# Scratch slots in the Vector engine's S5 discretisation chain (angle reduction and reciprocal of the squared modulus)

A Trainium2 kernel in raw Bass, reviewed for correctness before it was run.

## The reference

~~~python
import math
import jax, jax.numpy as jnp
from jax import lax
import numpy as np
D_MODEL = 1024
BATCH = 1
SEQ = 512
DEPTH = 1
D_SSM = 512
SSM_GROUP = 16
N_SSM_GROUPS = D_SSM // SSM_GROUP
SSM_STATE = 64
D_ATTN = 512
HEAD_DIM = 64
N_HEADS = D_ATTN // HEAD_DIM
D_MIX = D_SSM + D_ATTN
D_IN = D_SSM + 3 * D_ATTN
MOBA_BLOCK = 256
MOBA_TOPK = 3
Q_CHUNK = 32
N_BUCKETS = 32
MAX_DISTANCE = 128
N_MEM = 256
X_HEADS = 4
X_HEAD_DIM = 128
D_X = X_HEADS * X_HEAD_DIM
D_FF = 2816
CONV_W = 3
EPS = 1e-6
NEG = -1e30
kernel_name = 'hybrid_s5_moba_memxattn_convffn'
def rms_norm(x, g):
    xf = x.astype(jnp.float32)
    y = xf * lax.rsqrt(jnp.mean(xf * xf, axis=-1, keepdims=True) + EPS)
    return (y * g.astype(jnp.float32)).astype(x.dtype)
def t5_bucket(dist):
    n = jnp.maximum(dist, 0)
    max_exact = N_BUCKETS // 2
    nf = jnp.maximum(n, max_exact).astype(jnp.float32)
    large = max_exact + (jnp.log(nf / max_exact) / math.log(MAX_DISTANCE / max_exact)
                         * (N_BUCKETS - max_exact)).astype(jnp.int32)
    large = jnp.minimum(large, N_BUCKETS - 1)
    return jnp.where(n < max_exact, n, large)
def s5_mixer(u, lam_re, lam_im, log_step, b_re, b_im, c_re, c_im, d_skip, w_glu, b_glu):
    bsz, t = u.shape[0], u.shape[1]
    f32 = jnp.float32
    dt_ = u.dtype
    a_re = jnp.minimum(lam_re.astype(f32), -1e-4)
    a_im = lam_im.astype(f32)
    step = jnp.exp(log_step.astype(f32))[:, None]
    mag = jnp.exp(step * a_re)
    ab_re = mag * jnp.cos(step * a_im)
    ab_im = mag * jnp.sin(step * a_im)
    den = a_re * a_re + a_im * a_im
    p = ab_re - 1.0
    f_re = (p * a_re + ab_im * a_im) / den
    f_im = (ab_im * a_re - p * a_im) / den
    bb_re = f_re[..., None] * b_re - f_im[..., None] * b_im
    bb_im = f_re[..., None] * b_im + f_im[..., None] * b_re
    ug = u.reshape(bsz, t, N_SSM_GROUPS, SSM_GROUP)
    bu_re = jnp.einsum('btgc,gnc->btgn', ug, bb_re.astype(dt_))
    bu_im = jnp.einsum('btgc,gnc->btgn', ug, bb_im.astype(dt_))
    a_re_t = jnp.broadcast_to(ab_re.astype(dt_), (1, t) + ab_re.shape)
    a_im_t = jnp.broadcast_to(ab_im.astype(dt_), (1, t) + ab_im.shape)
    def combine(e1, e2):
        a1r, a1i, b1r, b1i = e1
        a2r, a2i, b2r, b2i = e2
        return (a2r * a1r - a2i * a1i,
                a2r * a1i + a2i * a1r,
                a2r * b1r - a2i * b1i + b2r,
                a2r * b1i + a2i * b1r + b2i)
    _, _, s_re, s_im = lax.associative_scan(combine, (a_re_t, a_im_t, bu_re, bu_im), axis=1)
    y = (jnp.einsum('gcn,btgn->btgc', c_re.astype(dt_), s_re)
         - jnp.einsum('gcn,btgn->btgc', c_im.astype(dt_), s_im))
    y = y.reshape(bsz, t, D_SSM) + d_skip * u
    y = jax.nn.gelu(y)
    return y * jax.nn.sigmoid(y @ w_glu + b_glu)
def moba_attention(q, k, v, rel_bias):
    bsz, t = q.shape[0], q.shape[1]
    f32 = jnp.float32
    nb = -(-t // MOBA_BLOCK)
    t_pad = nb * MOBA_BLOCK
    pad = ((0, 0), (0, t_pad - t), (0, 0), (0, 0))
    qp = jnp.pad(q, pad).transpose(0, 2, 1, 3)
    kb = jnp.pad(k, pad).transpose(0, 2, 1, 3).reshape(bsz, N_HEADS, nb, MOBA_BLOCK, HEAD_DIM)
    vb = jnp.pad(v, pad).transpose(0, 2, 1, 3).reshape(bsz, N_HEADS, nb, MOBA_BLOCK, HEAD_DIM)
    k_mean = jnp.mean(kb.astype(f32), axis=3).astype(q.dtype)
    top_k = min(MOBA_TOPK, nb)
    bias_t = rel_bias.T
    scale = HEAD_DIM ** -0.5
    b_ix = jnp.arange(bsz)[:, None, None, None]
    h_ix = jnp.arange(N_HEADS)[None, :, None, None]
    h_ix5 = h_ix[..., None]
    blk_ar = jnp.arange(MOBA_BLOCK, dtype=jnp.int32)
    blocks = jnp.arange(nb, dtype=jnp.int32)
    def chunk(c):
        q0 = c * Q_CHUNK
        own = q0 // MOBA_BLOCK
        qc = lax.dynamic_slice_in_dim(qp, q0, Q_CHUNK, axis=2)
        qpos = q0 + jnp.arange(Q_CHUNK, dtype=jnp.int32)
        gate = jnp.einsum('bhqd,bhnd->bhqn', qc, k_mean).astype(f32)
        gate = jnp.where(blocks < own, gate, -jnp.inf)
        gval, gidx = lax.top_k(gate, top_k)
        sel_ok = jnp.isfinite(gval)
        ks = kb[b_ix, h_ix, gidx]
        vs = vb[b_ix, h_ix, gidx]
        kpos_sel = gidx[..., None] * MOBA_BLOCK + blk_ar
        s_sel = jnp.einsum('bhqd,bhqskd->bhqsk', qc, ks).astype(f32) * scale
        s_sel = s_sel + bias_t[h_ix5, t5_bucket(qpos[:, None, None] - kpos_sel)].astype(f32)
        s_sel = jnp.where(sel_ok[..., None], s_sel, NEG)
        k_own = lax.dynamic_index_in_dim(kb, own, axis=2, keepdims=False)
        v_own = lax.dynamic_index_in_dim(vb, own, axis=2, keepdims=False)
        dist_own = qpos[:, None] - (own * MOBA_BLOCK + blk_ar)[None, :]
        s_own = jnp.einsum('bhqd,bhkd->bhqk', qc, k_own).astype(f32) * scale
        s_own = s_own + bias_t[:, t5_bucket(dist_own)].astype(f32)
        s_own = jnp.where(dist_own >= 0, s_own, NEG)
        logits = jnp.concatenate(
            [s_sel.reshape(bsz, N_HEADS, Q_CHUNK, top_k * MOBA_BLOCK), s_own], axis=-1)
        prob = jax.nn.softmax(logits, axis=-1).astype(v.dtype)
        p_sel = prob[..., :top_k * MOBA_BLOCK].reshape(bsz, N_HEADS, Q_CHUNK, top_k, MOBA_BLOCK)
        p_own = prob[..., top_k * MOBA_BLOCK:]
        return (jnp.einsum('bhqsk,bhqskd->bhqd', p_sel, vs)
                + jnp.einsum('bhqk,bhkd->bhqd', p_own, v_own))
    outs = lax.map(chunk, jnp.arange(t_pad // Q_CHUNK, dtype=jnp.int32))
    out = outs.transpose(1, 0, 3, 2, 4).reshape(bsz, t_pad, D_ATTN)
    return out[:, :t]
def memory_cross_attention(h, mem_n, w_q, w_kv, w_o, qn, kn):
    bsz, t = h.shape[0], h.shape[1]
    m = mem_n.shape[1]
    q = rms_norm((h @ w_q).reshape(bsz, t, X_HEADS, X_HEAD_DIM), qn)
    kv = mem_n @ w_kv
    k = rms_norm(kv[..., :D_X].reshape(bsz, m, X_HEADS, X_HEAD_DIM), kn)
    v = kv[..., D_X:].reshape(bsz, m, X_HEADS, X_HEAD_DIM)
    s = jnp.einsum('bqhd,bmhd->bhqm', q, k).astype(jnp.float32) * (X_HEAD_DIM ** -0.5)
    prob = jax.nn.softmax(s, axis=-1).astype(v.dtype)
    o = jnp.einsum('bhqm,bmhd->bqhd', prob, v).reshape(bsz, t, D_X)
    return o @ w_o
def conv_ffn(h, w_up, conv_w, conv_b, w_down):
    up = h @ w_up
    upc = lax.conv_general_dilated(
        up, conv_w.astype(up.dtype), window_strides=(1,), padding=[(CONV_W - 1, 0)],
        dimension_numbers=('NWC', 'WIO', 'NWC'), feature_group_count=2 * D_FF) + conv_b
    gate, val = upc[..., :D_FF], upc[..., D_FF:]
    return (jax.nn.silu(gate) * val) @ w_down
def setup_inputs(seed: int = 0) -> dict:
    key = jax.random.key(seed)
    ks = jax.random.split(key, 40)
    f32 = jnp.float32
    L = DEPTH
    def nrm(k, shape, scale):
        return jax.random.normal(k, shape, f32) * scale
    def gain(k, shape):
        return 1.0 + 0.02 * jax.random.normal(k, shape, f32)
    G, N, C = N_SSM_GROUPS, SSM_STATE, SSM_GROUP
    return {
        'x': nrm(ks[0], (BATCH, SEQ, D_MODEL), 1.0),
        'mem': nrm(ks[1], (BATCH, N_MEM, D_MODEL), 1.0),
        'norm_mix': gain(ks[2], (L, D_MODEL)),
        'w_in': nrm(ks[3], (L, D_MODEL, D_IN), D_MODEL ** -0.5),
        'attn_qn': gain(ks[4], (L, HEAD_DIM)),
        'attn_kn': gain(ks[5], (L, HEAD_DIM)),
        'ssm_lam_re': -0.5 + 0.01 * jax.random.normal(ks[6], (L, G, N), f32),
        'ssm_lam_im': jnp.pi * jnp.arange(N, dtype=f32) + 0.01 * jax.random.normal(ks[7], (L, G, N), f32),
        'ssm_log_step': jax.random.uniform(ks[8], (L, G), f32, minval=math.log(1e-3), maxval=math.log(1e-1)),
        'ssm_b_re': nrm(ks[9], (L, G, N, C), (2 * C) ** -0.5),
        'ssm_b_im': nrm(ks[10], (L, G, N, C), (2 * C) ** -0.5),
        'ssm_c_re': nrm(ks[11], (L, G, C, N), (2 * N) ** -0.5),
        'ssm_c_im': nrm(ks[12], (L, G, C, N), (2 * N) ** -0.5),
        'ssm_d': nrm(ks[13], (L, D_SSM), 0.5),
        'ssm_w_glu': nrm(ks[14], (L, D_SSM, D_SSM), D_SSM ** -0.5),
        'ssm_b_glu': nrm(ks[15], (L, D_SSM), 0.01),
        'gnorm_ssm': gain(ks[16], (L, D_SSM)),
        'gnorm_attn': gain(ks[17], (L, D_ATTN)),
        'w_out': nrm(ks[18], (L, D_MIX, D_MODEL), D_MIX ** -0.5),
        'rel_bias': nrm(ks[19], (N_BUCKETS, N_HEADS), 0.5),
        'norm_xattn': gain(ks[20], (L, D_MODEL)),
        'norm_mem': gain(ks[21], (L, D_MODEL)),
        'x_wq': nrm(ks[22], (L, D_MODEL, D_X), D_MODEL ** -0.5),
        'x_wkv': nrm(ks[23], (L, D_MODEL, 2 * D_X), D_MODEL ** -0.5),
        'x_wo': nrm(ks[24], (L, D_X, D_MODEL), D_X ** -0.5),
        'x_qn': gain(ks[25], (L, X_HEAD_DIM)),
        'x_kn': gain(ks[26], (L, X_HEAD_DIM)),
        'norm_ffn': gain(ks[27], (L, D_MODEL)),
        'ffn_w_up': nrm(ks[28], (L, D_MODEL, 2 * D_FF), D_MODEL ** -0.5),
        'ffn_conv_w': nrm(ks[29], (L, CONV_W, 1, 2 * D_FF), CONV_W ** -0.5),
        'ffn_conv_b': nrm(ks[30], (L, 2 * D_FF), 0.01),
        'ffn_w_down': nrm(ks[31], (L, D_FF, D_MODEL), D_FF ** -0.5),
    }
def reference(x, mem, norm_mix, w_in, attn_qn, attn_kn, ssm_lam_re, ssm_lam_im, ssm_log_step,
              ssm_b_re, ssm_b_im, ssm_c_re, ssm_c_im, ssm_d, ssm_w_glu, ssm_b_glu,
              gnorm_ssm, gnorm_attn, w_out, rel_bias, norm_xattn, norm_mem, x_wq, x_wkv, x_wo,
              x_qn, x_kn, norm_ffn, ffn_w_up, ffn_conv_w, ffn_conv_b, ffn_w_down):
    bsz, t = x.shape[0], x.shape[1]
    h = x
    for l in range(DEPTH):
        hn = rms_norm(h, norm_mix[l])
        proj = hn @ w_in[l]
        u_ssm = proj[..., :D_SSM]
        q = proj[..., D_SSM:D_SSM + D_ATTN].reshape(bsz, t, N_HEADS, HEAD_DIM)
        k = proj[..., D_SSM + D_ATTN:D_SSM + 2 * D_ATTN].reshape(bsz, t, N_HEADS, HEAD_DIM)
        v = proj[..., D_SSM + 2 * D_ATTN:].reshape(bsz, t, N_HEADS, HEAD_DIM)
        q = rms_norm(q, attn_qn[l])
        k = rms_norm(k, attn_kn[l])
        y_ssm = s5_mixer(u_ssm, ssm_lam_re[l], ssm_lam_im[l], ssm_log_step[l], ssm_b_re[l],
                         ssm_b_im[l], ssm_c_re[l], ssm_c_im[l], ssm_d[l], ssm_w_glu[l], ssm_b_glu[l])
        y_att = moba_attention(q, k, v, rel_bias)
        mixed = jnp.concatenate([rms_norm(y_ssm, gnorm_ssm[l]), rms_norm(y_att, gnorm_attn[l])], axis=-1)
        h = h + mixed @ w_out[l]
        h = h + memory_cross_attention(rms_norm(h, norm_xattn[l]), rms_norm(mem, norm_mem[l]),
                                       x_wq[l], x_wkv[l], x_wo[l], x_qn[l], x_kn[l])
        h = h + conv_ffn(rms_norm(h, norm_ffn[l]), ffn_w_up[l], ffn_conv_w[l], ffn_conv_b[l], ffn_w_down[l])
    return h
_drawn_inputs = setup_inputs
def setup_inputs(seed=0):
    import zlib
    import numpy as np
    out = dict(_drawn_inputs(seed))
    spreads = {}
    factors = {'attn_qn': 5.674,
     'attn_kn': 4.923,
     'ssm_lam_re': 64.0,
     'ssm_b_glu': 8.0,
     'gnorm_ssm': 5.247,
     'gnorm_attn': 5.437,
     'norm_xattn': 8.0,
     'norm_mem': 8.0,
     'x_qn': 8.0,
     'x_kn': 8.0,
     'norm_ffn': 5.36,
     'ffn_conv_b': 23.117}
    for name, (base, spread) in spreads.items():
        noise = np.random.default_rng([zlib.crc32(name.encode()), seed]).standard_normal(out[name].shape)
        drawn = base * np.exp(spread * noise) if base else spread * noise
        out[name] = __import__('jax').numpy.asarray(drawn.astype(out[name].dtype))
    for name, factor in factors.items():
        out[name] = (out[name] * factor).astype(out[name].dtype)
    return out
~~~

## The kernel before

This version failed with a data race:

~~~text
RaceCondition: Single-core race (core 0)
WRITE(sp) without proper synchronization with prior op READ(sp) which is DVE instruction #18, but this WRITE is only synchronized with DVE instructions through #17.
Prior Instruction I-1598 : DVE TensorScalarPtr wait:S[dve_step]>=10 out=[dt.float32@sp_set+144:[[384, 128], [1, 16]]] in=[dt.float32@sp_set+208:[[384, 128], [1, 16]], -1, 1.5707963267948966] op0=AluOpType.mult reverse0=False op1=AluOpType.add reverse1=False apply_transpose=False is_tensor_scalar_addr=False is_scalar_tensor_tensor=False is_tensor_tensor_scan=False negate_second_output=False  update:S[ang_ready]++1
Current Instruction I-1600 : DVE TensorTensor out=[dt.float32@sp_set+208:[[384, 128], [1, 16]]] in=[dt.float32@lam_set+16:[[56, 128], [1, 16]], dt.float32@lam_set+16:[[56, 128], [1, 16]]] op=AluOpType.mult  update:S[dve_step]++1
~~~

Parts that the change does not touch are left out, as marked.

~~~python
import math
from contextlib import ExitStack
import numpy as np
import concourse.bass as bass
from concourse import mybir
T = 512
TT = T // 128
D = 1024
KD = D // 128
DS = 512
G, CG, NS = 32, 16, 64
GP = G // 2
H, HD = 8, 64
M = 256
MT = M // 128
XH, XD = 4, 128
DF = 2816
FT = DF // 128
EPS = 1e-6
NEG = -1e30
NB, MAXD = 32, 128
L = 8
NC = T // L
QG = 8
NQ = G // QG
QP = QG // 2
GAINS = [("norm_xattn", 8), ("norm_mem", 8), ("norm_ffn", 8), ("gnorm_ssm", 4),
         ("gnorm_attn", 4), ("ssm_d", 4), ("ssm_b_glu", 4), ("x_qn", 1), ("x_kn", 1),
         ("attn_qn", 1), ("attn_kn", 1)]
N_GAIN = len(GAINS) + 2
COL = {}
# ... lines 32 to 35 left out
NG = _at
U_SSM, U_Q, U_K, U_V, U_MK, U_GLU = 0, 4, 8, 12, 16, 20
U_MV, U_OUT, U_XQ, U_XO, U_UP, U_DOWN = 22, 26, 34, 38, 42, 86
U_OA = U_OUT + 4
U_END = U_DOWN + FT
MK_AT = [0, 2, 4, 6]
GLU_AT = [8, 9, 10, 11]
MV_AT = [12, 14, 16, 19]
SOUT_AT = [23, 23, 24, 24, 25, 25, 26, 26, 27, 27, 28, 28, 29, 30, 31, 31]
XO_AT = [4, 5, 6, 8]
SPLIT_AT = {2: 20, 4: 21, 6: 22, 8: 23, 11: 24, 13: 25, 15: 26, 17: 27, 19: 28, 21: 29, 30: 30, 31: 31}
YA_AT = [13, 23, 26]
# ... lines 48 to 61 left out
def layer(nc, A, out):
    f32, f32r = mybir.dt.float32, mybir.dt.float32r
    ALU, ACT, AX = mybir.AluOpType, mybir.ActivationFunctionType, mybir.AxisListType
    scr_u = nc.dram_tensor("scr_u", (DS, L, NC), f32).ap()
    scr_y = nc.dram_tensor("scr_y", (NQ, 128, QG, NC), f32).ap()
    scr_t = nc.dram_tensor("scr_t", (H * 384,), f32).ap()
    scr_b = nc.dram_tensor("scr_b", (128 * H * 384,), f32).ap()
    ctx = ExitStack()
    with ctx:
        def sb(name, shape, dt=f32):
            return ctx.enter_context(nc.sbuf_tensor(name, shape, dt))
        def sem(name):
            return ctx.enter_context(nc.semaphore(name))
# ... lines 75 to 79 left out
        ones = sb("ones", [128, 1])
        lsrow = sb("lsrow", [GP, 2])
        relb = sb("relb", [NB + 1, H])
        gcol = sb("gcol", [128, NG])
        ccol = sb("ccol", [128, 4, 2 * FT])
        lam = sb("lam", [128, 3 * GP + KD])
        sp = sb("sp", [128, 24, GP])
        pw = sb("pw", [128, 2, GP, L + 1])
        nmx = sb("nmx", [128, 48])
        lsum = sb("lsum", [128, 48])
# ... lines 90 to 94 left out
        F = sb("F", [128, 4096 + 12416 + 2048 + 2048 + 2048 + 4096])
        def region(at, *dims):
# ... lines 97 to 101 left out
            return v.rearrange(f"p ({' '.join(names)}) -> p {' '.join(names)}",
                               **{k: d for k, d in zip(names, dims)})
        ph = region(0, 2, GP, NC)
        w1 = region(2048, 2, 2, 512)
        w1_turns = region(2048, 2, GP, NC)
        bias = region(0, H, 512)
        R0 = 4096
# ... lines 109 to 117 left out
        yb = region(R0 + 10112, 512)
        bmat = region(R0 + 10112, 2, GP, CG)
        yst = region(R0 + 10624, 512)
        cmat = region(R0 + 11136, 3, GP, CG)
        bb = region(R0 + 11904, 2, GP, CG)
        pbuf = region(R0, 2, 512)
        ptb = region(R0 + 1024, 2, 512)
# ... lines 125 to 134 left out
        crow = region(R0 + 8064, 2, 128)[0:88]
        prow = region(R0 + 8320, 3, 128)[0:GP]
        qk = region(R1 + 2048, TT, 512)
        sg = region(R1 + 2048, 4, 512)
# ... lines 139 to 152 left out
        pb = [ctx.enter_context(nc.psum_tensor(f"pb{i}", [128, 512], f32)) for i in range(8)]
# ... lines 154 to 192 left out
        XO_BANK, W_BANK = (0, 2, 1, 7), (0, 1, 2, 0, 3, 1, 2, 3)
# ... lines 194 to 197 left out
        def plan():
            use(4, "lam")
            for b in range(4):
                use(b, f"xa{b}")
# ... lines 202 to 256 left out
        DONE = {m: f"u{m}" for m in range(4)}
# ... lines 258 to 401 left out
        EV = [("x", TT, D), ("mem", MT, D), ("q", TT * H, HD), ("k", TT * H, HD), ("mk", MT * XH, XD),
              ("ss", TT, DS), ("ya", TT, DS), ("x2", TT, D)]
        EV += [(f"qx{t}", XH, XD) for t in range(TT)] + [(f"x3{t}", 1, D) for t in range(TT)]
        EVN = {n: i for i, (n, _, _) in enumerate(EV)}
# ... lines 406 to 541 left out
        def _(pool):
# ... lines 543 to 547 left out
            def mul(o, a, b):
                return nc.gpsimd.tensor_tensor(o, a, b, ALU.mult)
            def cmul(o_re, o_im, a_re, a_im, b_re, b_im, t1, t2, sign=ALU.add):
                mul(t1, a_re, b_re)
                link(mul(t2, a_im, b_im))
# ... lines 553 to 569 left out
            def powers(tab, top):
                m = 1
                while m < top:
                    k = min(m, top - m)
                    t1, t2 = view(ptmp[:, 0, :], GP, k), view(ptmp[:, 1, :], GP, k)
                    b = [tab[:, i, :, m:m + 1].to_broadcast([128, GP, k]) for i in range(2)]
                    link(cmul(tab[:, 0, :, m + 1:m + 1 + k], tab[:, 1, :, m + 1:m + 1 + k],
                              tab[:, 0, :, 1:1 + k], tab[:, 1, :, 1:1 + k], b[0], b[1], t1, t2))
# ... lines 578 to 580 left out
            c = lambda i: sp[:, i, :]
            ab_re, ab_im, a_im = pw[:, 0, :, 1], pw[:, 1, :, 1], lam[:, GP:2 * GP]
            pool.wait_ge(ones_ok, 1)
            pool.wait_ge(den_ready, 1)
            pool.wait_ge(sin_ready, 1)
            mul(ab_re, c(5), c(10))
            link(mul(ab_im, c(5), c(8)))
            link(sub(c(14), ab_re, ones[:, 0:1].to_broadcast([128, GP])))
            mul(c(15), c(14), c(11))
            mul(c(16), ab_im, a_im)
            mul(c(17), ab_im, c(11))
            link(mul(c(18), c(14), a_im))
            nc.gpsimd.tensor_tensor(c(15), c(15), c(16), ALU.add)
            link(sub(c(17), c(17), c(18)))
            mul(c(0), c(15), c(12))
            link(mul(c(1), c(17), c(12)))
            pool.wait_ge(b_in, 32)
            t1, t2 = view(ptmp[:, 0, :], GP, CG), view(ptmp[:, 1, :], GP, CG)
            fb = [sp[:, i, :].unsqueeze(2).to_broadcast([128, GP, CG]) for i in (0, 1)]
            link(cmul(bb[:, 0], bb[:, 1], fb[0], fb[1], bmat[:, 0], bmat[:, 1], t1, t2))
            powers(pw, L)
# ... lines 602 to 641 left out
            for i in range(EVN["mk"], len(EV)):
                name, w, _ = EV[i]
                if name == "ss":
                    pool.wait_ge(ysq_ready, 4)
                    nc.gpsimd.tensor_tensor(sg[:, 0, :], sg[:, 0, :], sg[:, 1, :], ALU.add)
                    link(nc.gpsimd.tensor_tensor(sg[:, 2, :], sg[:, 2, :], sg[:, 3, :], ALU.add))
                    nc.gpsimd.tensor_tensor(to_tokens(sg[:, 1, :]), sg[:, 0, :].rearrange("p (i k) -> p i k", i=L),
                                            sg[:, 2, :].rearrange("p (i k) -> p i k", i=L), ALU.add)\
                        .then_inc(ysum_ready, 1)
                pool.wait_ge(ms_ready, i + 1)
                nc.gpsimd.tensor_tensor(ev(rs, name), ev(ms, name), mhalf[:, 0:w], ALU.pow).then_inc(pow_ready, 1)
        @block.scalar
        def _(act):
# ... lines 655 to 668 left out
            def x_half_hi(half):
                for d in range(KD):
                    p = read(act, f"x{'ac'[half]}{d // 2}")
                    A_(xs[:, 0, d, half * 256:half * 256 + 256], p[:, d % 2 * 256:d % 2 * 256 + 256], ACT.Copy,
                       scale=lam[:, 3 * GP + d:3 * GP + d + 1]).then_inc(act_hi, 1)
            lam_rows = [A[n][0].rearrange("(a b) n -> a (b n)", b=2) for n in ("ssm_lam_re", "ssm_lam_im")]
            act.dma_start(prow[:, 0, :], lam_rows[0]).then_inc(par_in, 16)
            act.dma_start(prow[:, 1, :], lam_rows[1]).then_inc(par_in, 16)
            act.dma_start(lsrow[:, :], A["ssm_log_step"][0].rearrange("(a b) -> a b", b=2)).then_inc(par_in, 16)
            act.dma_start(nrow[:, :], A["norm_mix"][0].rearrange("(a n) -> a n", n=128)).then_inc(par_in, 16)
            after_drain(act, "lam")
            A_(sp[:, 2, :], lam[:, 2 * GP:3 * GP], ACT.Exp).then_inc(stp_ready, 1)
            x_half_hi(0)
            split_hi(act, 0)
# ... lines 683 to 844 left out
                    A_(sg[:, c, :], uT[:, c, :], ACT.Square).then_inc(ysq_ready, 1)
                if s in YA_AT:
                    ya_square(YA_AT.index(s))
                if s - 1 in YA_AT:
                    ya_hi(YA_AT.index(s - 1))
                if s == 20:
                    evac("mv0", xv[:, 0, :])
                    evac("mv1", xv[:, 1, :])
                if s == 22:
                    for i in range(2):
                        drained(A_(kxT[:, 2 * i:2 * i + 2, :].rearrange("p h m -> p (h m)"), read(act, f"kx{i}")[:, :],
                                   ACT.Copy, scale=gcol[:, COL["x_kn"]:COL["x_kn"] + 1]), f"kx{i}")
                if s in (16, 17):
                    for c in (2 * (s - 16), 2 * (s - 16) + 1):
                        act.wait_ge(y2_ready, c + 1)
                        g = COL["gnorm_ssm"] + c
                        A_(to_tokens(xs[:, 0, c, :]), uT[:, c, :].rearrange("p (i k) -> p i k", i=L),
                           ACT.Copy, scale=gcol[:, g:g + 1]).then_inc(act_hi, 1)
            split_hi(act, U_OA + 2)
            ya_square(TT - 1)
            split_hi(act, U_OA + 3)
            ya_hi(TT - 1)
            def x_hi(name, t):
                for half in range(2):
                    tile_hi(f"{name}{t}{half}", xs[:, 0, 4 * half:4 * half + 4, t * 128:(t + 1) * 128])
            def h_square(name, last_add, event, i, t):
                after_drain(act, f"{last_add}{t}1")
                row_square(act, event, i, hres[:, t, :])
            for t in range(TT):
                if t == TT - 1:
                    split_hi(act, U_XQ)
                    split_hi(act, U_XQ + 1)
                    split_hi(act, U_XQ + 2)
                h_square("x2", "o", "x2", t, t)
                if t >= 1:
                    x_hi("x2", t - 1)
            split_hi(act, U_XQ + 3)
            x_hi("x2", TT - 1)
            act.wait_ge(x2r_ready, 1)
            def qx_rows(t):
                c = EVC["x2"] + t
                drained(A_(qk[:, t, :], read(act, f"qx{t}")[:, :], ACT.Copy, scale=rs[:, c:c + 1]), f"qx{t}")
            def xo_hi(t):
                tile_hi(f"xo{t}", bs[:, 0, :].rearrange("p (a n) -> p a n", a=4)[:, :, t * 128:(t + 1) * 128])
            qx_rows(0)
            qx_rows(1)
            def x_probabilities(s):
                if s >= 2:
                    read(act, f"xp{s - 2}")
                p = read(act, f"xs{s}")
                act.wait_ge(logit_ready, TT * H + s + 1)
                drained(A_(pbuf[:, s % 2, 0:M], p[:, 0:M], ACT.Exp, bias=nmx[:, 32 + s:33 + s],
                           accum_out=lsum[:, 32 + s:33 + s]), f"xs{s}")
            x_probabilities(0)
            for s in range(TT * XH):
                if s % 2 == 1:
                    xp_evac(act, lambda o, i: A_(o, i, ACT.Copy), s - 1)
                if s + 1 < TT * XH:
                    x_probabilities(s + 1)
                if s in (2, 6):
                    qx_rows(2 + s // 6)
                if s in (7, 11, 15):
                    xo_hi((s - 7) // 4)
                if s in XO_AT:
                    split_hi(act, U_XO + XO_AT.index(s))
                if s == 13:
                    h_square("x3", "w", "x30", 0, 0)
            xo_hi(TT - 1)
            h_square("x3", "w", "x31", 0, 1)
            x_hi("x3", 0)
            split_hi(act, U_UP)
            x_hi("x3", 1)
            h_square("x3", "w", "x32", 0, 2)
            split_hi(act, U_UP + 1)
            split_hi(act, U_UP + 2)
            h_square("x3", "w", "x33", 0, 3)
            split_hi(act, U_UP + 3)
            x_hi("x3", 2)
            x_hi("x3", 3)
            def up_round(i, first=False, split=None):
                for j in range(4):
                    p = read(act, f"f{j}", i)
                    if not first:
                        act.wait_ge(hff_ready, i * 2 + (j % 2 - 1))
                    tap, shift = (ccol_flat[:, bass.ds(i * 2 + (c * 2 * FT + j % 2 + FT * (j // 2)), 1)] for c in (2, 3))
                    A_(cv[:, j, :], p[:, :], ACT.Identity, scale=tap, bias=shift).then_inc(conv_ready, 1)
                    split_next(act, split_hi, i, j)
                    if j < 2:
                        after_drain(act, f"f{j}", i)
                        A_(cv[:, j, :], cv[:, j, :], ACT.Silu).then_inc(gate_ready, 1)
            def down_hi(n, r=0):
                act.wait_ge(hff_ready, r * 4 + (n + 1))
                if n >= 4:
                    wait_unit(act, U_DOWN + n - 4, r)
                A_(bs[:, 0, n % 4 * 512:n % 4 * 512 + 512], hff_flat[:, bass.ds(r * (4 * T) + n * T, T)], ACT.Copy)\
                    .then_inc(act_hi, 1)
            up_round(0, first=True)
            with act.Fori(1, FT // 2 - 1) as i:
                up_round(i)
            for n in range(4):
                down_hi(n)
            up_round(FT // 2 - 1)
            with act.Fori(0, FT // 4 - 1) as r:
                for n in range(4, 8):
                    split_hi(act, U_DOWN + n, r)
                    down_hi(n, r)
            for n in range(FT // 4 * 4, FT):
                split_hi(act, U_DOWN + n)
                down_hi(n)
        @block.vector
        def _(dve):
            n_step, n_hi = [0], [0]
            def link(ins):
                n_step[0] += 1
                ins.then_inc(dve_step, 1)
                dve.wait_ge(dve_step, n_step[0])
            V = nc.vector
            def tt(o, a, b, op):
                return V.tensor_tensor(o, a, b, op)
            def ts(o, a, s1, s2, o1, o2):
                return V.tensor_scalar(o, a, s1, s2, o1, o2)
            def stt(o, a, s1, b, o1, o2):
                return V.scalar_tensor_tensor(out=o, in0=a, scalar=s1, in1=b, op0=o1, op1=o2)
            def lo_of(src, hi, lo, g=1.0):
                n_hi[0] += 1
                dve.wait_ge(act_hi, n_hi[0])
                return stt(lo, src, g, hi.bitcast(f32), ALU.mult, ALU.subtract)
            def mean_sq(name):
                n = EV[EVN[name]][2]
                ts(ev(ms, name), ev(sq, name), 1.0 / n, EPS, ALU.mult, ALU.add).then_inc(ms_ready, 1)
            def root(name, ready=None):
                w = EV[EVN[name]][1]
                if EVN[name] < EVN["mk"]:
                    dve.wait_ge(rs_ready, EVN[name] + 1)
                else:
                    dve.wait_ge(pow_ready, EVN[name] - EVN["mk"] + 1)
                r, t = ev(rs, name), rt[:, 1, 0:w]
                link(tt(t, r, r, ALU.mult))
                link(tt(t, t, ev(ms, name), ALU.mult))
                link(ts(t, t, -0.5, 1.5, ALU.mult, ALU.add))
                last = tt(r, r, t, ALU.mult)
                if ready is None:
                    link(last)
                else:
                    last.then_inc(ready, 1)
            def scale_rows(name, dst, src, tiles):
                for t in range(tiles):
                    c = EVC[name] + t
                    V.tensor_scalar_mul(dst[:, t, :], src[:, t, :], rs[:, c:c + 1]).then_inc(xn_ready, 1)
            def head_event(name, src, tiles, heads, pre):
                for t in tiles:
                    after_drain(dve, f"{pre}{t}")
                    at = t - tiles[0]
                    if name in head_sq:
                        sqr = head_sq[name][:, t, :]
                    else:
                        sqr = sqr_late
                        link(tt(sqr, src[:, t, :], src[:, t, :], ALU.mult))
                    c = EVC[name] + at * heads
                    link(V.reduce_sum(sq[:, c:c + heads], sqr.rearrange("p (h n) -> p h n", h=heads), AX.X))
                mean_sq(name)
            def head_rows(name, src, tiles, heads, width):
                root(name)
                for t in tiles:
                    c = EVC[name] + (t - tiles[0]) * heads
                    v = src[:, t, :].rearrange("p (h n) -> p h n", h=heads)
                    tt(v, v, rs[:, c:c + heads].unsqueeze(2).to_broadcast([128, heads, width]), ALU.mult)\
                        .then_inc(xn_ready, 1)
            V.memset(ones[:, :], 1.0).then_inc(ones_ok, 1)
            V.memset(quart[:, :], math.pi / 2)
            dve.wait_ge(ones_ok, 1)
            one = ones[:, 0:1].to_broadcast([128, NC])
            V.tensor_tensor_scan(kidx[:, :], one, one, -1.0, ALU.mult, ALU.add)
            V.memset(relb[NB:NB + 1, :], NEG).then_inc(relb_ok, 1)
            dve.wait_ge(par_in, 64)
            V.tensor_copy(prow[:, 2, :].rearrange("p (b n) -> p b n", b=2),
                          lsrow[:, :].unsqueeze(2).to_broadcast([GP, 2, NS])).then_inc(step_row, 1)
            p = read(dve, "lam")
            drained(V.tensor_copy(lam[:, :], p[:, 0:3 * GP + KD]), "lam")
            after_drain(dve, "lam")
            c = lambda i: sp[:, i, :]
            dve.wait_ge(stp_ready, 1)
            link(V.tensor_scalar_min(c(11), lam[:, 0:GP], -1e-4))
            tt(c(3), c(11), c(2), ALU.mult).then_inc(sa_ready, 1)
            link(tt(c(4), lam[:, GP:2 * GP], c(2), ALU.mult))
            MAGIC = 12582912.0
            C1 = 6.28125
            C2 = round((2 * math.pi - C1) * 2 ** 22) / 2 ** 22
            C3 = 2 * math.pi - C1 - C2
            TOP = 3.141592
            link(ts(c(12), c(4), 1 / (2 * math.pi), MAGIC, ALU.mult, ALU.add))
            link(V.tensor_scalar_sub(c(12), c(12), MAGIC))
            link(stt(c(7), c(12), -C1, c(4), ALU.mult, ALU.add))
            link(stt(c(7), c(12), -C2, c(7), ALU.mult, ALU.add))
            link(stt(c(7), c(12), -C3, c(7), ALU.mult, ALU.add))
            link(ts(c(7), c(7), TOP, -TOP, ALU.min, ALU.max))
            link(V.tensor_scalar_mul(c(13), c(7), -1.0))
            link(tt(c(13), c(13), c(7), ALU.max))
            ts(c(9), c(13), -1.0, math.pi / 2, ALU.mult, ALU.add).then_inc(ang_ready, 1)
            tt(c(12), c(11), c(11), ALU.mult)
            link(tt(c(13), lam[:, GP:2 * GP], lam[:, GP:2 * GP], ALU.mult))
            link(tt(c(12), c(12), c(13), ALU.add))
            V.reciprocal(c(12), c(12)).then_inc(den_ready, 1)
            def x_half_lo(half):
                for d in range(KD):
                    at = slice(half * 256, half * 256 + 256)
                    p = read(dve, f"x{'ac'[half]}{d // 2}")
                    ins = lo_of(p[:, d % 2 * 256:d % 2 * 256 + 256], xs[:, 0, d, at], xs[:, 1, d, at],
                                lam[:, 3 * GP + d:3 * GP + d + 1])
                    if d % 2 == 1:
                        drained(ins, f"x{'ac'[half]}{d // 2}")
            def turn_step():
                link(V.tensor_scalar_mul(c(19), c(7), L / (2 * math.pi)))
                link(V.tensor_scalar_add(c(20), c(19), MAGIC))
                link(stt(c(20), c(20), MAGIC, c(19), ALU.subtract, ALU.subtract))
                link(V.tensor_scalar_add(c(21), c(20), 96.0))
                link(V.tensor_scalar_sub(c(21), c(21), 96.0))
                link(tt(c(22), c(20), c(21), ALU.subtract))
            shape = [128, GP, NC]
            steps = kidx[:, :].unsqueeze(1).to_broadcast(shape)
            ta, tb, tc = w1_turns[:, 0], w1_turns[:, 1], ph[:, 0]
            def turns():
                tt(ta, c(21).unsqueeze(2).to_broadcast(shape), steps, ALU.mult)
                link(tt(tb, c(22).unsqueeze(2).to_broadcast(shape), steps, ALU.mult))
                link(tt(tc, ta, tb, ALU.add))
                link(V.tensor_scalar_add(tc, tc, MAGIC))
                link(stt(tc, tc, MAGIC, ta, ALU.subtract, ALU.subtract))
                link(tt(tb, tb, tc, ALU.subtract))
                link(ts(tb, tb, 0.4999999, -0.4999999, ALU.min, ALU.max))
                stt(ta, tb, -1.0, tb, ALU.mult, ALU.max).then_inc(turn_ready, 1)
            x_half_lo(0)
            split_lo(dve, 0)
            turn_step()
            split_lo(dve, 1)
            x_half_lo(1)
            split_lo(dve, 2)
            split_lo(dve, 3)
            dve.wait_ge(sq_done, TT)
            mean_sq("x")
            root("x", xr_ready)
            p = read(dve, "xb")
            drained(V.tensor_copy(xbc, p[:, :]), "xb")
            after_drain(dve, "xb")
            by_step = lambda a: a.rearrange("p (k i) -> p i k", i=L)
            def u_evac(m):
                p = read(dve, f"u{m}")
                drained(tt(uT[:, m, :].rearrange("p (i k) -> p i k", i=L), by_step(p[:, :]), by_step(xbc), ALU.mult),
                        f"u{m}")
            u_evac(0)
            u_evac(1)
            turns()
            split_lo(dve, U_Q)
            dve.wait_ge(sq_done, TT + MT)
            mean_sq("mem")
            u_evac(2)
            root("mem")
            scale_rows("mem", memr, memr, MT)
            split_lo(dve, U_Q + 1)
            u_evac(3)
            after_drain(dve, "par")
            b = COL["ssm_b_glu"]
            V.tensor_scalar_mul(hbglu[:, :], gcol[:, b:b + 4], 0.5).then_inc(hb_ready, 1)
            split_lo(dve, U_Q + 2)
            split_lo(dve, U_Q + 3)
            for i in range(4):
                p = read(dve, f"m{i}")
                dve.wait_ge(act_hi, n_hi[0] + 2)
                for j in range(2):
                    cc = COL["norm_mem"] + 2 * i + j
                    at = slice(i * 512 + j * M, i * 512 + (j + 1) * M)
                    ins = lo_of(p[:, j * M:(j + 1) * M], bs[:, 0, at], bs[:, 1, at], gcol[:, cc:cc + 1])
                drained(ins, f"m{i}")
            def scan(q):
                if q == 0:
                    dve.wait_ge(ph_ready, 1)
                else:
                    dve.wait_ge(z_ready, q)
                if q >= 1:
                    read(dve, f"yo{q - 1}")
                vr = read(dve, f"vr{q}")[:, 0:QP * NC].rearrange("p (g k) -> p g k", g=QP)
                vi = read(dve, f"vi{q}")[:, 0:QP * NC].rearrange("p (g k) -> p g k", g=QP)
                co, si = (ph[:, i, q * QP:(q + 1) * QP, :] for i in range(2))
                t = [dtmp[:, i] for i in range(4)]
                zr, zi = zb[:, 0], zb[:, 1]
                tt(t[0], vr, co, ALU.mult)
                drained(tt(t[3], vr, si, ALU.mult), f"vr{q}")
                tt(t[1], vi, si, ALU.mult)
                drained(tt(t[2], vi, co, ALU.mult), f"vi{q}")
                after_drain(dve, f"vr{q}")
                after_drain(dve, f"vi{q}")
                tt(zr, t[0], t[1], ALU.add)
                link(tt(zi, t[2], t[3], ALU.subtract))
                for g in range(QP):
                    decay = sp[:, 6, q * QP + g:q * QP + g + 1].to_broadcast([128, NC])
                    V.tensor_tensor_scan(t[0][:, g, :], decay, zr[:, g, :], 0.0, ALU.mult, ALU.add)
                    last = V.tensor_tensor_scan(t[1][:, g, :], decay, zi[:, g, :], 0.0, ALU.mult, ALU.add)
                link(last)
                tt(t[2], t[0], co, ALU.mult)
                link(tt(t[3], t[1], si, ALU.mult))
                link(tt(zr, t[2], t[3], ALU.subtract))
                tt(t[2], t[0], si, ALU.mult)
                link(tt(t[3], t[1], co, ALU.mult))
                tt(zi, t[2], t[3], ALU.add).then_inc(z_ready, 1)
            def skip_in(q):
                dve.wait_ge(y_in[q], 16 * QG)
                g = gcol[:, COL["ssm_d"] + q:COL["ssm_d"] + q + 1]
                stt(uT[:, q, :], uT[:, q, :], g, yst, ALU.mult, ALU.add).then_inc(zz_ready, 1)
            def transposed(pre, dst, gain, scale, tiles=range(TT)):
                for t in tiles:
                    p = read(dve, f"{pre}{t}")
                    drained(ts(dst[:, :, t * 128:(t + 1) * 128], p[:, :].rearrange("p (a b) -> p a b", a=4),
                               gcol[:, COL[gain]:COL[gain] + 1], scale, ALU.mult, ALU.mult), f"{pre}{t}")
            split_lo(dve, 8)
            split_lo(dve, 9)
            split_lo(dve, 10)
            scan(0)
            head_event("q", qk, range(TT), H, "q")
            split_lo(dve, 11)
            head_rows("q", qk, range(TT), H, HD)
            split_lo(dve, 12)
            scan(1)
            split_lo(dve, 13)
            skip_in(0)
            split_lo(dve, 14)
            scan(2)
            head_event("k", qk, range(TT), H, "k")
            split_lo(dve, 15)
            head_rows("k", qk, range(TT), H, HD)
            skip_in(1)
            split_lo(dve, 16)
            scan(3)
            split_lo(dve, 17)
            skip_in(2)
            split_lo(dve, 18)
            V.memset(bias[:, :, 0:256], 0.0).then_inc(far_zero, 1)
            split_lo(dve, 19)
            dve.wait_ge(far_zero, 1)
            dve.wait_ge(bias_in, 16)
            def normalise(bank, l0, heads, width, t):
                p = read(dve, bank)
                link(V.reciprocal(rl[:, 0:heads], lsum[:, l0:l0 + heads]))
                drained(tt(yrow[:, t, :].rearrange("p (h n) -> p h n", h=heads),
                           p[:, :].rearrange("p (h n) -> p h n", h=heads),
                           rl[:, 0:heads].unsqueeze(2).to_broadcast([128, heads, width]), ALU.mult), bank)
                after_drain(dve, bank)
            def tile_lo(name, hi, lo, last=True):
                ins = lo_of(read(dve, name)[:, :].rearrange("p (a n) -> p a n", a=4), hi, lo)
                drained(ins, name)
            def ya_lo(t):
                at = slice(t * 128, (t + 1) * 128)
                tile_lo(f"ya{t}", xs[:, 0, 4:8, at], xs[:, 1, 4:8, at])
            def residual(name, t, half, factor=1.0):
                o = hres[:, t, half * 512:(half + 1) * 512]
                drained(stt(o, read(dve, name)[:, :], factor, o, ALU.mult, ALU.add), name)
            def logits(s):
                h, n = s % H, (s // H + 1) * 128
                p = read(dve, f"sc{s}")
                V.tensor_tensor_reduce(out=p[:, 0:n], in0=p[:, 0:n], in1=bias[:, h, 512 - n:512], scale=-1.0,
                                       scalar=3.0e38, op0=ALU.add, op1=ALU.min,
                                       accum_out=nmx[:, s:s + 1]).then_inc(logit_ready, 1)
            logits(0)
            for s in range(TT * H):
                if s + 1 < TT * H:
                    logits(s + 1)
                if s in (9, 17, 25):
                    qd = (s - 9) // 8
                    normalise(f"pv{qd}", H * qd, H, HD, qd)
                if s >= 2 and s % 2 == 0:
                    pt_evac(dve, V.tensor_copy, s - 1)
                if s == 4:
                    skip_in(3)
                if s == 8:
                    head_event("mk", mkrow, range(MT), XH, "mk")
                if s == 10:
                    head_rows("mk", mkrow, range(MT), XH, XD)
                if s - 1 in YA_AT:
                    ya_lo(YA_AT.index(s - 1))
                if s - 2 in GLU_AT:
                    m = GLU_AT.index(s - 2)
                    after_drain(dve, f"z{m}")
                    link(ts(sg[:, m, :], sg[:, m, :], 0.5, 0.5, ALU.mult, ALU.add))
                    tt(uT[:, m, :], uT[:, m, :], sg[:, m, :], ALU.mult).then_inc(y2_ready, 1)
                if s == 19:
                    p = read(dve, "ss")
                    drained(V.tensor_copy(ev(sq, "ss"), p[:, 0:TT]), "ss")
                    after_drain(dve, "ss")
                    mean_sq("ss")
                if s == 21:
                    root("ss")
                if s in (17, 18):
                    for cc in (2 * (s - 17), 2 * (s - 17) + 1):
                        g = gcol[:, COL["gnorm_ssm"] + cc:COL["gnorm_ssm"] + cc + 1]
                        dve.wait_ge(y2_ready, cc + 1)
                        ins = lo_of(uT[:, cc, :].rearrange("p (i k) -> p i k", i=L), to_tokens(xs[:, 0, cc, :]),
                                    to_tokens(xs[:, 1, cc, :]), g)
                        if cc == 3:
                            ins.then_inc(ym_ready, 1)
                if s == 23:
                    dve.wait_ge(h_in, 16 * TT)
                for n in range(2 * TT):
                    if s == SOUT_AT[2 * n + 1] + 1:
                        residual(f"g{n // 2}{n % 2}", n // 2, n % 2, rs[:, EVC["ss"] + n // 2:EVC["ss"] + n // 2 + 1])
# ... lines 1247 to 1356 left out
            def up_round(i):
                for j in range(4):
# ... lines 1359 to 1361 left out
                    tap = [ccol_flat[:, bass.ds(i * 2 + (c * 2 * FT + j % 2 + FT * (j // 2)), 1)] for c in (0, 1)]
                    stt(o[:, 1:], p[:, 0:T - 1], tap[1], o[:, 1:], ALU.mult, ALU.add).then_inc(dve_step, 1)
                    dve.wait_ge(dve_step, i * 4 + (before_up + j + 1))
                    drained(stt(o[:, 2:], p[:, 0:T - 2], tap[0], o[:, 2:], ALU.mult, ALU.add), f"f{j}")
                    split_next(dve, split_lo, i, j)
                    if j >= 2:
# ... lines 1368 to 1389 left out
            for b in range(8):
                t, half = b // 2, b % 2
                o = hres[:, t, half * 512:(half + 1) * 512]
                tt(o, o, read(dve, f"d{b}")[:, :], ALU.add).then_inc(res_ready, 1)
        @block.tensor
        def _(pe):
# ... lines 1396 to 1460 left out
            pe.wait_ge(step_row, 1)
            p = fill(pe, "lam")
            for i in range(3):
                tr(p[:, i * GP:(i + 1) * GP], prow[:, i, :])
            filled(tr(p[:, 3 * GP:3 * GP + KD], nrow[:, :]), "lam")
            for t in range(1, TT):
                x_transposes(t)
# ... lines 1468 to 1612 left out
            NMK = N0 + 2 * TT + MT
# ... lines 1614 to 1826 left out
INPUTS = ["x", "mem", "norm_mix", "w_in", "attn_qn", "attn_kn", "ssm_lam_re", "ssm_lam_im", "ssm_log_step",
# ... lines 1828 to 1830 left out
def kernel(**inputs):
# ... lines 1832 to 1835 left out
    for name in INPUTS:
        a = np.ascontiguousarray(inputs[name])
        arrays[f"in_{name}"] = a
        aps[name] = nc.dram_tensor(f"in_{name}", a.shape, mybir.dt.from_np(a.dtype), kind="ExternalInput").ap()
    arrays["in_buckets"] = bucket_table()
    aps["buckets"] = nc.dram_tensor("in_buckets", (NB + 1, 384), mybir.dt.float32, kind="ExternalInput").ap()
    out = nc.dram_tensor("out_0", (1, T, D), mybir.dt.float32, kind="ExternalOutput").ap()
# ... lines 1843 to 1846 left out
~~~

## The change

The Vector engine prepares the S5 parameters in 16-column slots of `sp`. It reduces the angle `step * a_im`, forms the argument of the cosine for the Scalar engine, and computes `1 / (a_re^2 + a_im^2)` for the Pool engine. The square of `a_im` now goes to slot 23, so the denominator chain does not reuse the slot that holds the absolute angle. The two chains can then follow each other without an extra wait.

~~~diff
--- before.py
+++ after.py
@@ -1041,10 +1041,10 @@
             link(V.tensor_scalar_mul(c(13), c(7), -1.0))
             link(tt(c(13), c(13), c(7), ALU.max))
             ts(c(9), c(13), -1.0, math.pi / 2, ALU.mult, ALU.add).then_inc(ang_ready, 1)
             tt(c(12), c(11), c(11), ALU.mult)
-            link(tt(c(13), lam[:, GP:2 * GP], lam[:, GP:2 * GP], ALU.mult))
-            link(tt(c(12), c(12), c(13), ALU.add))
+            link(tt(c(23), lam[:, GP:2 * GP], lam[:, GP:2 * GP], ALU.mult))
+            link(tt(c(12), c(12), c(23), ALU.add))
             V.reciprocal(c(12), c(12)).then_inc(den_ready, 1)
             def x_half_lo(half):
                 for d in range(KD):
                     at = slice(half * 256, half * 256 + 256)
~~~

## The check

The check is the build for the chip, then a run in the instruction-level simulator with its race detector on. The run must end, and the outputs must be finite and agree with the reference within bounds. The ways it can end:

A. it passes
B. a data race: two accesses to the same memory (SBUF, PSUM or DRAM) that nothing orders, a PSUM bank conflict among them
C. a semaphore race: a wait that different increments can meet, or an increment or clear that is not ordered with a wait and can change what the wait sees
D. deadlock or hang: instructions wait on each other for ever, whether the build finds the cycle, the simulator stops, or the run times out
E. NaN or inf turns up in an output or on the way
F. wrong values: finite, but they differ from the reference by more than the check allows
G. a read of memory that was never written or still holds another tile's data, or an access out of bounds
H. the build refuses the kernel: no space, an operand or instruction that the hardware rules do not allow, or a check of the builder such as low-precision accumulation
I. the chip stops the program with an error

## The review, before the run

**The reported race.** `ts(c(9), c(13), ...)` increments only `ang_ready`, which the Vector engine does not wait on here. The last satisfied wait was `dve_step >= 10`, which covers instructions through #17, and the `ts` is #18. The old `tt(c(13), lam..., lam...)` then wrote the slot that #18 was still reading. The Trainium skill ("VectorE: DVE Perf Modes") says the drain between two instructions is no data fence, so a wait or another slot is needed. After the change, nothing that follows in the visible Vector code writes `c(13)`.

**Bounds and first use of slot 23.** `sp` is `[128, 24, GP]`, so index 23 is the last legal slot, at columns 368 to 383 of 384. It is written in full before `link(tt(c(12), c(12), c(23), ALU.add))` reads it. It cannot be an uninitialised read.

**Other users of slot 23.**
- The visible Vector code uses 2 to 4, 6, 7, 9, 11 to 13 and 19 to 22.
- Pool uses 0, 1, 5, 8, 10, 11, 12 and 14 to 18.
- The visible Scalar code writes slot 2.
- The omitted Scalar lines must produce 5, 6, 8 and 10 from 3, 7 and 9.
- No visible line names 23, but the omitted Scalar and Pool lines cannot be checked.

**The rest of the denominator chain.**
- `tt(c(12), c(11), c(11))` overwrites a slot last read by the three `stt` lines, which are all linked by step 7.
- Its result and `c(23)` are both covered by the link on the `c(23)` instruction. That wait, at step 11, reaches through #20.
- The add is linked before `V.reciprocal(c(12), c(12)).then_inc(den_ready, 1)`.
- Pool waits on `den_ready` before it reads `c(12)` or `c(11)`.

**Semaphore counts.** The number of `link` calls is unchanged. `before_up`, and the in-loop wait `i * 4 + (before_up + j + 1)`, therefore keep their values. No increment was added or removed.

**Hazards of the same kind further on.** The old run stopped at the 20th Vector instruction, so later code also has to hold.
- `turn_step` links every write. `c(7)` is only read there, and the Scalar engine only reads it too.
- `turns` writes `ta` and `tb` under links. The last `stt(ta, tb, -1.0, tb, ...)` follows linked reads of `ta`.
- `turns` reuses the `w1` area after `u_evac(1)`.
- `scan` reuses `dtmp` only after `z_ready >= q`, which the last reader increments. It rewrites `zb` after `yo{q-1}`. Inner reuse of `t[2]`, `t[3]` and `zr` is linked.
- `root("x", xr_ready)` leaves its last read of `rt` unlinked. The wait for bank `xb` comes before the next `root`, presumably ordered through the PE's use of `xr_ready`.
- `normalise` and `head_event` link or drain every reuse of `rl` and `sqr_late`.

**Pool.** The products into 15 to 18 share one link before they are combined. `powers` fills exponents 2, 3 to 4 and 5 to 8, which ends at L = 8.

**Numerics.** The value is still `a_re^2 + a_im^2`. With `lam_re` scaled by 64, `a_re` is near -32, so the denominator is well away from zero. `c(7)` is clipped to ±3.141592, so `c(9) = pi/2 - |c(7)|` lies within ±pi/2. The reduction uses at most about three turns, and `C1 = 6.28125` multiplies exactly.

**Least trusted place.** It is the omitted code: a hidden user of slot 23, or a later race that the early stop concealed. Both visible chains close, and the surrounding synchronisation is consistent.

Chances: A 70%, B 13%, C 2%, D 3%, E 2%, F 6%, G 2%, H 1%, I 1%.

Forecast: A

## The result

The version failed with a data race.

~~~text
PsumBankConflict: PSUM bank conflict (core 0): DVE READ(pb0) and the earlier Activation READ(pb0) both use PSUM bank 0, partitions 0-31, and nothing orders them: the earlier instruction is Activation instruction #7 and engine DVE is only synchronized with Activation instructions through #6. Two engines may not access one 2048-byte PSUM bank within the same 32-partition quadrant at the same time, reads included and whether or not their bytes overlap (here partitions 0-127 on Activation and 0-127 on DVE): the bank is one single-ported RAM per partition and the hardware does not arbitrate. On trn2 the NEFF runs to completion and NRT reports TRAINIUM_NC_ERROR_TYPE_PSUM_COLLISION (NRT_EXEC_COMPLETED_WITH_ERR, code 1004), a colliding read can return corrupted data and a colliding Activation or DVE write is mostly dropped; measured for every pairing of a PE write, an Activation read or write and a DVE read or write in one block, clean across quadrants and across banks. Order the two with a semaphore wait, or put them on different banks. (neuron-cc's scheduler fences such pairs, in a pass concourse does not run; Tile serializes the accesses to each PSUM bank.)
Prior Instruction I-539 : ACT Activation wait:S[bank_full0]>=1 out=[dt.float32r@xs_set+512:[[8192, 128], [1, 256]]] in=[dt.float32@pb0_set+256:[[512, 128], [1, 256]], 0, dt.float32@lam_set+49:[[56, 128], [1, 1]], 0] func=ActivationFunctionType.Copy  update:S[act_hi]++1
Current Instruction I-1607 : DVE TensorScalarPtr wait:S[act_hi]>=1 out=[dt.float32r@xs_set+4096:[[8192, 128], [1, 256]]] in=[dt.float32@pb0_set:[[512, 128], [1, 256]], dt.float32@lam_set+48:[[56, 128], [1, 1]], dt.float32@xs_set:[[8192, 128], [1, 256]]] op0=AluOpType.mult reverse0=False op1=AluOpType.subtract reverse1=False apply_transpose=False is_tensor_scalar_addr=False is_scalar_tensor_tensor=True is_tensor_tensor_scan=False negate_second_output=False 
~~~

## The repair

A later version passed the same check. Against the failing version:

~~~diff
--- before.py
+++ after.py
@@ -1043,18 +1043,20 @@
             ts(c(9), c(13), -1.0, math.pi / 2, ALU.mult, ALU.add).then_inc(ang_ready, 1)
             tt(c(12), c(11), c(11), ALU.mult)
             link(tt(c(23), lam[:, GP:2 * GP], lam[:, GP:2 * GP], ALU.mult))
             link(tt(c(12), c(12), c(23), ALU.add))
             V.reciprocal(c(12), c(12)).then_inc(den_ready, 1)
             def x_half_lo(half):
                 for d in range(KD):
                     at = slice(half * 256, half * 256 + 256)
                     p = read(dve, f"x{'ac'[half]}{d // 2}")
+                    if d % 2 == 0:
+                        dve.wait_ge(act_hi, n_hi[0] + 2)
                     ins = lo_of(p[:, d % 2 * 256:d % 2 * 256 + 256], xs[:, 0, d, at], xs[:, 1, d, at],
                                 lam[:, 3 * GP + d:3 * GP + d + 1])
                     if d % 2 == 1:
                         drained(ins, f"x{'ac'[half]}{d // 2}")
             def turn_step():
                 link(V.tensor_scalar_mul(c(19), c(7), L / (2 * math.pi)))
                 link(V.tensor_scalar_add(c(20), c(19), MAGIC))
                 link(stt(c(20), c(20), MAGIC, c(19), ALU.subtract, ALU.subtract))
                 link(V.tensor_scalar_add(c(21), c(20), 96.0))
~~~

## Why

**Not the changed lines.** Slot 23 removes the reported reuse of `c(13)`. The new run reports a later Vector instruction, I-1607 instead of I-1600, so the old race no longer stops it. The fault lies in `x_half_lo`, the next instructions in Vector order, which the change left alone. In the earlier version the same lines were present, and that run stopped before them.

**Two readers, one bank.** Each `x{'ac'[half]}{d // 2}` bank holds two 256-column halves, one for even `d` and one for odd `d`. The Scalar engine reads both halves in `x_half_hi`. Each read ends with `.then_inc(act_hi, 1)`. The Vector engine reads the same halves in `x_half_lo` through `lo_of`, which does `n_hi[0] += 1` and then `dve.wait_ge(act_hi, n_hi[0])`.

**The trip, by the operands.**
- The prior instruction reads `pb0_set+256` with scale `lam_set+49`. `3 * GP + d` with `GP` = 16 gives 49 for `d` = 1.
- The current instruction reads `pb0_set` with scale `lam_set+48`, so `d` = 0. Its output `xs_set+4096` is `xs[:, 1, 0, 0:256]`, so `half` = 0.

**Order of events.**
1. Scalar `d` = 0 reads columns 0 to 255 of bank 0 and raises `act_hi` to 1.
2. Scalar `d` = 1 starts to read columns 256 to 511 of the same bank.
3. Vector `d` = 0 has `n_hi[0]` = 1, waits for `act_hi >= 1`, and may read bank 0 while step 2 is running.

The wait orders the data dependence: the high part of `d` = 0 exists before its low part is computed. It says nothing about the Scalar engine's other read of that bank. This is why the message says the Vector engine is synchronised with Scalar instructions through #6 and the conflicting one is #7. The columns are disjoint, but the rule goes by bank and quadrant.

Odd `d` does not have this gap. Vector `d` = 1 waits for `act_hi >= 2`, by which time both Scalar reads of bank 0 are complete. The same gap exists at every even `d`. At `d` = 2 the wait is `act_hi >= 3`, while Scalar `d` = 3 may still read `xa1`. The checker stopped at the first pair, so the others are read from the code.

**A sibling loop has the guard.** The `m{i}` loop also splits one bank into two column halves. It runs `dve.wait_ge(act_hi, n_hi[0] + 2)` after `read(dve, f"m{i}")`, before either `lo_of`.

**The repair.** The two added lines in `x_half_lo` are the whole of it: `if d % 2 == 0:` and `dve.wait_ge(act_hi, n_hi[0] + 2)`. At `d` = 0 of the first half the wait becomes `act_hi >= 2`, at `d` = 2 it becomes 4, and so on. Both Scalar reads of a bank are then finished before the Vector engine touches it. The wait orders the two accesses themselves, so it cures the conflict. The visible `x_half_hi` has no wait on this Vector pass between the two reads of a pair, and the later version passed, so the longer wait closes no cycle. The `c(23)` lines are only context in that diff.

**Not settled.** The runs do not show whether the other even trips would have been reported one by one. They also do not show how far the two reads overlap in time.

## On a chip

Yes, if the two reads overlap. The Trainium skill ("PSUM — Partial Sum Buffer") reports that a Scalar read and a Vector read in one bank and quadrant raised the collision error in every run measured, disjoint columns included, and that colliding reads mostly return wrong data, so `xs` would probably be corrupted and the run would probably end with status 1004. The page adds that near the edge of the overlap reads came back wrong even without the error. Nothing shown times the two reads on a chip, so the overlap here rests on the missing order in the code.

## The review in hindsight

The section "Hazards of the same kind further on" said that "later code also has to hold" and then began with "`turn_step` links every write." It stepped over `x_half_lo`, which stands between the changed lines and `turn_step` and supplies the next Vector instructions to run. The points it listed concern the reuse of SBUF storage. The PSUM banks that two engines read together were never listed, although a bank conflict counts as a data race in this check.

That "the surrounding synchronisation is consistent" was therefore assumed. Setting `x_half_hi` beside `x_half_lo` shows two Scalar reads per bank, each raising `act_hi` by 1, and, before the first Vector read of the bank, a wait for only the first of them. The `m{i}` loop has `dve.wait_ge(act_hi, n_hi[0] + 2)` for the same split, and `x_half_lo` has no such line.

The review placed least trust in "the omitted code: a hidden user of slot 23, or a later race that the early stop concealed". A concealed later race was the right idea, but it lay in printed code. The finding that the `c(13)` race was closed fits the run.

## What to carry to other kernels

When a race stopped the previous run, the instructions just after the stopping point have not been checked, so read them first and in program order. For every PSUM bank that two engines read, count the reads of each engine: a wait that covers only the other engine's read of one half of a bank does not order that engine's later read of the other half, and disjoint columns do not help. When one loop carries a bank-wide wait such as `n_hi[0] + 2`, look for sister loops with the same split that lack it.
